# A change to a kernel

A Trainium2 kernel in raw Bass. Each change is traced through the code before it is run; then its result is given, and at the end why.

## The inputs

From the reference program:

~~~python
D_MODEL = 1024
BATCH = 1
SEQ = 1024
DEPTH = 1
HEAD_DIM = 64
A_HEADS = 8
B_HEADS = 8
IDX_HEADS = 8
IDX_DIM = 64
DILATED_PATTERNS = ((128, 1), (512, 4), (2048, 16))
TOPK_MAX = 256
D_A = A_HEADS * HEAD_DIM
D_B = B_HEADS * HEAD_DIM
D_FF = ((8 * D_MODEL + 767) // 768) * 256
ROPE_THETA = 10000.0
RMS_EPS = 1e-6
BLOCK = 128
ATTN_SCALE = HEAD_DIM ** -0.5
IDX_SCALE = (IDX_DIM ** -0.5) * (IDX_HEADS ** -0.5)
IN_SPLITS = (D_A, D_A, D_A, D_B, HEAD_DIM, HEAD_DIM, IDX_HEADS * IDX_DIM, IDX_DIM, IDX_HEADS, D_MODEL, D_MODEL)
IN_OFFSETS = tuple(int(o) for o in np.cumsum(IN_SPLITS)[:-1])
D_IN = int(sum(IN_SPLITS))
MLA_HEADS = 4
MLA_NOPE = 128
MLA_ROPE = 64
MLA_V = 128
Q_LORA = D_MODEL // 4
KV_LORA = D_MODEL // 8
MLA_QK = MLA_NOPE + MLA_ROPE
MLA_WIDTH = MLA_HEADS * MLA_V
DIFF_HEADS = 4
DIFF_D = 64
DIFF_V = 2 * DIFF_D
DIFF_QK_WIDTH = DIFF_HEADS * 2 * DIFF_D
DIFF_WIDTH = DIFF_HEADS * DIFF_V
MIX_WIDTH = MLA_WIDTH + DIFF_WIDTH
D_FF_2 = 4 * D_MODEL
def setup_inputs(seed=0):
    out = dict(first_inputs(seed))
    for name, value in second_inputs(seed + 1).items():
        if name != "x":
            out[name + "_2"] = value
    return out
def setup_inputs(seed=0):
    import zlib
    import numpy as np
    out = dict(_drawn_inputs(seed))
    spreads = {}
    factors = {'norm_mix': 4.861,
     'norm_ffn': 2.951,
     'attn_norm_w_2': 2.816,
     'q_a_norm_w_2': 8.0,
     'kv_a_norm_w_2': 8.0,
     'mla_q_norm_w_2': 8.0,
     'mla_k_norm_w_2': 8.0,
     'diff_q_norm_w_2': 5.674,
     'diff_k_norm_w_2': 6.226,
     'diff_out_norm_w_2': 41.178,
     'mlp_norm_w_2': 9.195}
    for name, (base, spread) in spreads.items():
        noise = np.random.default_rng([zlib.crc32(name.encode()), seed]).standard_normal(out[name].shape)
        drawn = base * np.exp(spread * noise) if base else spread * noise
        out[name] = __import__('jax').numpy.asarray(drawn.astype(out[name].dtype))
    for name, factor in factors.items():
        out[name] = (out[name] * factor).astype(out[name].dtype)
    return out
~~~

## The kernel

This version passes the check below. Parts that the changes do not touch are left out, as marked.

~~~python
from contextlib import ExitStack
import math
import numpy as np
import concourse.bass as bass
from concourse import mybir
F32 = mybir.dt.float32
F32R = mybir.dt.float32r
ACT = mybir.ActivationFunctionType
ALU = mybir.AluOpType
AX = mybir.AxisListType
P = 128
T = 1024
D = 1024
QT = T // P
DC = D // P
HALF = 512
CH = P * DC
HD = 64
TOPK = 256
D_FF = 2816
D_FF2 = 4096
EPS = 1e-6
ATTN_SCALE = HD ** -0.5
IDX_SCALE = (HD ** -0.5) * (8 ** -0.5)
MLA_QK = 192
MLA_SCALE = MLA_QK ** -0.5
LAM_INIT = 0.8 - 0.6 * math.exp(0.0)
MASKED = -1e30
UNREACHABLE = -3e38
TAKEN = -3.4e38
SPAN = 1920
QA, KA, VA, QB, KB, VB, QI, KI, WI, GA, GB = 0, 512, 1024, 1536, 2048, 2112, 2176, 2688, 2752, 2760, 3784
CQ, CKV, KR, DQ, DK, DV = 0, 256, 384, 448, 960, 1472
GAINS = {"mix": (0, 8), "ffn": (8, 8), "final": (16, 8), "attn2": (24, 8), "mlp2": (32, 8), "q_a": (40, 2),
# ... lines 35 to 57 left out
    def __init__(self, sem, known):
        self.sem, self.known, self.count = sem, known, 0
    def mark(self, *key, by=1):
        self.count += by
        self.known[key] = self.count
        return self.sem, by
    def at(self, *key):
        return self.sem, self.known.get(key, 1) if self.known is not None else 1
    def loop(self, *key, total):
        self.known[key] = self.count
        self.count += total
        return self.count - total
    def base(self, *key):
        return self.known.get(key, 0)
def emit(nc, known, a):
    ctx = ExitStack()
    with ctx:
        _emit(nc, ctx, known, a)
def _emit(nc, ctx, known, a):
    base0 = (nc.sbuf_base + 63) // 64 * 64
    def at(name, offset, shape, dt=F32):
        return nc.alloc_sbuf_tensor_at(name, shape, dt, offset=base0 + offset)
    K = 1024
    G1, G2, WB, M0, X0, R0 = 0, 64 * K, 128 * K, 152 * K, 152 * K + 7424, 184 * K + 7424
    g1h, g1l = at("g1_hi", G1, [P, DC, T], F32R), at("g1_lo", G1 + 32 * K, [P, DC, T], F32R)
# ... lines 83 to 88 left out
    ones = at("ones_sb", M0 + 4608, [P, P])
    blocks = at("blocks_sb", M0 + 5120, [P, P])
    causal = at("causal_sb", M0 + 5632, [P, P])
    gains = at("gains", M0 + 6144, [P, 58])
    eps_c = at("eps_c", M0 + 6400, [P, 1])
    lam_v = at("lam_v", M0 + 6464, [HD, 8])
    lam_e = at("lam_e", M0 + 6528, [P, 4])
    mn = at("mn", M0 + 6592, [P, 8])
# ... lines 97 to 100 left out
    tab = at("tab", M0 + 7104, [HD, 4])
# ... lines 102 to 117 left out
    acc_at = [sum(P * (j + 1) for j in range(i)) for i in range(QT + 1)]
    acc = at("idx_acc", G2 + 46 * K, [P, acc_at[QT]])
    xt = [at(f"xt{s}", G2 + 16 * K + 4 * K * s, [P, QT, P]) for s in range(DC)]
    xs = [at(f"xs{s}", G2 + 8 * K + 4 * K * s, [P, T]) for s in range(2)]
    gst_a = at("gst_a", X0 + 16 * K, [P, T])
    zb = at("rope_in", X0 + 20 * K, [P, T])
    gst_b = [at(f"gst_b{s}", R0 + 4 * K * s, [P, T]) for s in range(2)]
    abias = at("abias_sb", X0 + 24 * K, [P, T])
    vf = at("v_f", X0 + 28 * K, [P, T])
    oh = at("onehot_sb", G1, [HD, 2 * T])
    ohr = at("onehot_r", G1 + 8 * K, [HD, 2 * T], F32R)
    brow = [at(f"brow{s}", G1 + 16 * K + 8 * K * s, [P, 2 * T]) for s in range(2)]
    tabf, tabh = at("tab_full", G1 + 32 * K, [HD, P]), at("tab_hi", G1 + 33 * K, [HD, P], F32R)
    tabr = at("tab_parts", G1 + 34 * K, [HD, P], F32R)
    sgab = [at("sg_a", R0 + 8 * K, [P, T]), at("sg_b", R0 + 12 * K, [P, T])]
    ta, tb = at("t_a", R0, [P, T]), at("t_b", R0 + 4 * K, [P, T])
    NB = {"x": X0, "r": R0, "y": X0 + 16 * K}
# ... lines 135 to 150 left out
    sqr = [at(f"sqr{s}", G1 + 4 * K + 4 * K * s, [P, T]) for s in range(3)]
# ... lines 152 to 160 left out
    sqn = [at(f"sqn{s}", G1 + 16 * K + 4 * K * s, [P, T]) for s in range(2)]
# ... lines 162 to 166 left out
    big = [ctx.enter_context(nc.psum_tensor(f"big{s}", [P, T], F32)) for s in range(2)]
    tbank = [ctx.enter_context(nc.psum_tensor(f"tbank{s}", [P, HALF], F32)) for s in range(2)]
    obank = [ctx.enter_context(nc.psum_tensor(f"obank{s}", [P, HALF], F32)) for s in range(2)]
    def dram(name, shape):
        return nc.dram_tensor(name, shape, F32, kind="Internal").ap()
    x_spill = dram("x_spill", [DC, P, T])
    g_spill = dram("g_spill", [2 * DC, P, T])
    b_spill = dram("b_spill", [4, P * 2 * T])
    def sig(name):
        return Signal(ctx.enter_context(nc.semaphore(name)), known.setdefault(name, {}))
    w_in_dma = [sig(f"w_loaded{s}") for s in range(2)]
    s_whi, s_wlo = sig("w_hi_done"), sig("w_lo_done")
    s_big = sig("big_done")
    s_rel = sig("big_released")
    s_arel = sig("big_read_act")
    s_tb, s_te = sig("tbank_done"), sig("tbank_read")
    s_o, s_oe = sig("obank_done"), sig("obank_read")
    s_cst = [sig(f"const{n}") for n in range(4)]
    s_xl = [sig(f"x_loaded{s}") for s in range(DC)]
    s_sp = [sig(f"spilled{s}") for s in range(2)]
    s_bsp = [sig(f"bias_spilled{s}") for s in range(2)]
    s_bl = [sig(f"bias_loaded{s}") for s in range(2)]
    s_gsp = [sig(f"gate_spilled{s}") for s in range(2)]
# ... lines 190 to 193 left out
    s_nh, s_sq = sig("norm_hi"), sig("norm_square")
    s_nl = sig("norm_lo")
    s_ss = sig("squares_summed")
# ... lines 197 to 207 left out
    s_mm, s_msq = sig("max_prepared"), sig("head_squares")
# ... lines 209 to 212 left out
    def cols(w, c0, n=P, k0=0, kn=None):
        kn = w.shape[0] if kn is None else kn
        return w[k0:k0 + kn, c0:c0 + n].rearrange("(k p) m -> p k m", p=P)
    def raw(s, k, m, o=0):
        return w_raw[s][:, o:o + k * m].rearrange("p (k m) -> p k m", k=k)
    pieces = {}
    def std(name, w, c0, k0=0, kn=None):
        kn_ = w.shape[0] if kn is None else kn
        pieces[name] = lambda s: [(raw(s, kn_ // P, P), cols(w, c0, P, k0, kn_))]
    def mixed(name, w, parts):
        pieces[name] = lambda s: [(raw(s, DC, P)[:, :, m0:m0 + n], cols(w, c0, n)) for m0, c0, n in parts]
# ... lines 224 to 273 left out
    S = []
    add = lambda *x: S.append(x)
    for h in range(4):
        add("biasrow", h)
    add("lam")
    for j in range(DC):
        add("xin", j)
    add("rope", "qi0")
    add("ss", "mix")
    add("tables", "b1")
    add("rope", "qi1")
    add("kiwi")
    add("wi_t")
    add("idx", 0)
    add("rope", "qi2")
    add("idx", 1)
    add("rope", "qi3")
    add("idx", 2)
    add("lin", "va0")
    add("rope", "qa0")
    add("rope", "ka0")
    add("idx", 3)
# ... lines 296 to 299 left out
    def topk(us):
        n0 = len(rounds) - len(left)
        t = 0.0
        while left and t + cost(left[0][0]) / 2 < us:
            t += cost(left.pop(0)[0])
        n1 = len(rounds) - len(left)
        if n1 > n0:
            add("topk", n0, n1)
    def topk_until(tile):
        n0 = len(rounds) - len(left)
        while left and left[0][0] < tile:
            left.pop(0)
        n1 = len(rounds) - len(left)
        if n1 > n0:
            add("topk", n0, n1)
# ... lines 315 to 327 left out
            for f in filler.get(n, []):
                add(*f)
        return prev
    A_TOPK, B_TOPK, FILL_TOPK = 0.7, 1.5, 9.0
    add("v_t", "va0")
    carry = None
    gate = iter(range(16))
# ... lines 335 to 352 left out
    def mask_for(s):
        i = s[2]
        if i not in masked:
            masked.add(i)
            if i >= 2:
                topk_until(i + 1)
                add("mask", i)
# ... lines 360 to 402 left out
    mnorms = [(q, h) for h in range(4) for q in "qk"]
# ... lines 404 to 428 left out
    def chunk_of(stage, x):
        if stage in ("rope", "lin"):
            return x[0]
        if stage in ("kiwi", "kbvb", "uqr"):
            return stage
        if stage == "krope":
            return "kr"
        if stage == "gate":
            return f"ga{x[0]}" if x[0] < DC else f"gb{x[0] - DC}"
        if stage in ("up", "mh", "out"):
            return f"{stage}{x[0]}"
        return f"out2_{x[0]}" if stage == "out2" else None
# ... lines 441 to 444 left out
        elif stage in ("mlp1", "mlp2"):
# ... lines 446 to 449 left out
    W = {name: w for w, name in enumerate(order)}
    NW = len(order)
# ... lines 452 to 473 left out
    def keys(st, i):
        return P * (i + 1) if st["causal"] else T
    def tgroups(st):
        last = st["tiles"][1] if st["causal"] else QT - 1
        return [[k for k in (k0, k0 + 1) if k <= last] for k0 in range(0, last + 1, 2)]
# ... lines 479 to 500 left out
    def gst(j):
        return gst_b[j % 2] if j in gates_in_b else gst_a
    def nb_of(key):
        if key in ("q_a", "kv_a"):
            return nb["y"]
        if key == "attn2":
            return nb["f"]
        return nb["x" if key == "mix" else "r"]
    def ss_of(key):
        return sskv if key == "kv_a" else nb_of(key)["ss"]
    def root_of(key):
        return nb_of(key)["rt"]
    def r_of(key):
        return {"kv_a": rkv, "final": r_fin}.get(key, r_rep)
    def load_bias(sp, h):
        sp.wait_ge(*s_bsp[h % 2].at(h))
        rows = b_spill[h][127:127 + P * (2 * T - 1)].rearrange("(p m) -> p m", p=P)
        sp.dma_start(dbias[h % 2][:, :], rows[:, 0:SPAN]).then_inc(*s_bl[h % 2].mark(h, by=16))
    pair = {}
    block = ctx.enter_context(nc.Block())
    @block.tensor
    def _(pe):
        jobs = []
        tn, on, pn = [0], [0], [0]
        def take(key, by):
            n = len(jobs)
            if n >= 2:
                last, reader = jobs[n - 2]
                pe.wait_ge(*reader.at(*last))
            jobs.append((key, by))
            pair[key] = n % 2
            return big[n % 2]
        def passes(out, m, slot, terms):
            total = len(terms)
            for n, (col, hi, lo, ready) in enumerate(terms):
                if ready is not None:
                    pe.wait_ge(*ready)
                for q, (w, x) in enumerate(((w_hi, hi), (w_hi, lo), (w_lo, hi))):
                    for h in range(2):
                        ins = pe.matmul(out[0:m, HALF * h:HALF * h + HALF], w[slot][:, col:col + m],
                                        x[:, HALF * h:HALF * h + HALF], start=(n == 0 and q == 0),
                                        stop=(n == total - 1 and q == 2))
            return ins
        def weight_job(name, key, m, terms, by=s_rel, end=True):
            w = W[name]
            pe.wait_ge(s_wlo.sem, w + 1)
            out = take(key, by)
            passes(out, m, w % 2, terms).then_inc(*s_big.mark(*key))
            if end:
                s_big.known[("w", w)] = s_big.count
        def chunk_terms(xh, xl, n=DC, k0=0, ready=None, col=0):
            return [(col + P * k, xh[:, k0 + k, :], xl[:, k0 + k, :], ready(k) if ready else None) for k in range(n)]
        def full_product(key, by, terms):
            out = take(key, by)
            for h in range(2):
                for n, (w, x) in enumerate(terms):
                    ins = pe.matmul(out[:, HALF * h:HALF * h + HALF], w, x[:, HALF * h:HALF * h + HALF],
                                    start=n == 0, stop=n == len(terms) - 1)
            ins.then_inc(*s_big.mark(*key))
        def to_tokens(name, src, r0, m, ready, per_bank):
            pe.wait_ge(*ready)
            for b in range(QT // per_bank):
                if tn[0] >= 2:
                    pe.wait_ge(s_te.sem, tn[0] - 1)
                for q in range(per_bank):
                    i = per_bank * b + q
                    ins = pe.transpose(tbank[tn[0] % 2][:, m * q:m * q + m], src[r0:r0 + m, P * i:P * i + P],
                                       ident[r0:r0 + m, r0:r0 + m])
                ins.then_inc(*s_tb.mark("t", name, b))
                tn[0] += 1
        pe.wait_ge(*s_cst[0].at())
        pe.wait_ge(*s_mm.at("ones"))
        seen = set()
        def once(tag, *waits):
            if tag not in seen:
                seen.add(tag)
                for w in waits:
                    pe.wait_ge(*w)
        for stage, *x in S:
            if stage == "biasrow":
                h, = x
                pe.wait_ge(*s_mm.at("tabr", h))
                for q in range(2):
                    out = take(("br", h, q), s_rel)
                    for b in range(2):
                        ins = pe.matmul(out[:, HALF * b:HALF * b + HALF], tabr[:, :],
                                        ohr[:, T * q + HALF * b:T * q + HALF * b + HALF], start=True, stop=True)
                    ins.then_inc(*s_big.mark("br", h, q))
            elif stage == "lam":
                pe.wait_ge(*s_mm.at("lamp"))
                out = take(("lam",), s_arel)
                pe.matmul(out[:, 0:2], ones[0:HD, :], lam_v[:, 4:6], start=True, stop=True).then_inc(*s_big.mark("lam"))
            elif stage == "xin":
                j, = x
                pe.wait_ge(*s_xl[j].at("xin", j))
                out = take(("xin", j), s_rel)
                for i in range(QT):
                    ins = pe.transpose(out[:, P * i:P * i + P], xt[j][:, i, :], ident[:, :])
                ins.then_inc(*s_big.mark("xin", j))
            elif stage == "ss":
                key, = x
                n = {"q_a": 2, "kv_a": 1}.get(key, DC)
                pe.wait_ge(*s_ss.at(key, n - 1))
                full_product(("ss", key), s_rel if key == "attn2" else s_arel, [(ones[:, :], ss_of(key)[:, :])])
            elif stage in ("rope", "lin"):
# ... lines 606 to 766 left out
            elif stage == "dnorm":
                which, h = x
                pe.wait_ge(*s_msq.at(which, h))
                sq = nb["y"]["sq"][0 if which == "dq" else 1]
                full_product(("dnorm", which, h), s_arel, [(blocks[:, :], sq[:, :])])
            elif stage == "donorm":
                h, = x
                pe.wait_ge(*s_msq.at("do", h))
                full_product(("donorm", h), s_arel, [(ones[:, :], nb["y"]["ss"][:, :])])
            elif stage == "uqr":
# ... lines 777 to 785 left out
                weight_job(f"mh{h}", ("mh", h, "v"), P, kv(1))
            elif stage == "mn1":
                which, h = x
                pe.wait_ge(*s_msq.at(which, h))
                r = HD * (h % 2)
                n = mnorms.index((which, h))
                rope_sq = sqr[h // 2 if which == "q" else 2]
                out = take(("mn", which, h), s_arel)
                for b in range(2):
                    c = slice(HALF * b, HALF * b + HALF)
                    pe.matmul(out[:, c], ones[:, :], sqn[n % 2][:, c], start=True, stop=False)
                    ins = pe.matmul(out[:, c], ones[r:r + HD, :], rope_sq[r:r + HD, c], start=False, stop=True)
                ins.then_inc(*s_big.mark("mn", which, h))
            elif stage == "yout":
                j, = x
                pe.wait_ge(*s_rel.at("mlp2", j))
# ... lines 802 to 806 left out
    def _(act):
        tn, pn, rn = [0], [0], [0]
        pt_log = []
        def split(w):
            if w >= NW:
                return
            act.wait_ge(*w_in_dma[w % 2].at(w))
            if w >= 2:
                act.wait_ge(*s_big.at("w", w - 2))
            act.activation(w_hi[w % 2][:, :], w_raw[w % 2][:, :], ACT.Copy).then_inc(*s_whi.mark(w))
        def norm(key, j, xj, ready, gain, dest, free=(), scale=1.0):
            act.wait_ge(*ready)
            for f in free:
                act.wait_ge(*f)
            g = GAINS[gain][0] + j
            n = nb_of(key)
            if dest is not None:
                act.activation(dest, xj, ACT.Copy, scale=gains[:, g:g + 1]).then_inc(*s_nh.mark(key, j))
            if j >= 2:
                act.wait_ge(*s_ss.at(key, j - 2))
            act.activation(n["sq"][j % 2][:, :], xj, ACT.Square, scale=scale).then_inc(*s_sq.mark(key, j))
        def read_bank(key, dest, width, free=()):
            act.wait_ge(*s_tb.at(*key))
            for f in free:
                act.wait_ge(*f)
            src = tbank[tn[0] % 2][:, 0:width]
            if len(dest.shape) == 3:
                src = src.rearrange("p (i m) -> p i m", i=dest.shape[1])
            act.activation(dest, src, ACT.Copy).then_inc(*s_te.mark(*key))
            tn[0] += 1
        def root(key, mean, dest, free=(), final=None):
            final = dest if final is None else final
            if rt_log:
                act.wait_ge(*s_r.at(*rt_log[-1]))
            rt_log.append(key)
            act.wait_ge(*s_big.at(*key))
            for f in free:
                act.wait_ge(*f)
            act.activation(dest, big[pair[key]][:, :], ACT.Ln, scale=mean, bias=eps_c[:, :]).then_inc(*s_arel.mark(*key))
            act.wait_ge(*s_arel.at(*key))
            act.activation(final, dest, ACT.Exp, scale=-0.5).then_inc(*s_r.mark(*key))
        def exp_ln_tables():
            act.preload_act_table_set("natural_log_exp_and_others")
        swap_log, rt_log = [], []
        def take_out(key, rows):
            act.wait_ge(*s_big.at(*key))
            if swap_log:
                act.wait_ge(*s_swap.at(*swap_log[-1]))
                act.wait_ge(*(s_hn if swap_log[-1] in (("kiwi",), ("kbvb",)) else s_cos).at(*swap_log[-1]))
            act.activation(zb[0:rows, :], big[pair[key]][0:rows, :], ACT.Copy).then_inc(*s_arel.mark(*key))
            swap_log.append(key)
        exps = []
        def exp_next():
            if exps:
                key, p, c = exps.pop(0)
                act.wait_ge(*s_rel.at(*key))
                act.activation(p, p, ACT.Exp, scale=-1.0, bias=mn[:, c:c + 1], accum_out=sm[:, c:c + 1]).then_inc(*s_ex.mark(*key))
        act.wait_ge(*s_cst[1].at())
        act.wait_ge(*s_mm.at("ones"))
        split(0)
        for stage, *x in S:
# ... lines 868 to 874 left out
                take_out((x[0],), P)
            elif stage in ("kiwi", "kbvb"):
                take_out((stage,), HD + 8 if stage == "kiwi" else P)
            if stage == "lam":
                act.wait_ge(*s_big.at("lam"))
                act.activation(lam_e[:, 0:2], big[pair[("lam",)]][:, 0:2], ACT.Exp).then_inc(*s_arel.mark("lam"))
            elif stage == "xin":
                j, = x
                norm("mix", j, xs[j % 2][:, :], s_rel.at("xin", j), "mix", g1h[:, j, :],
                     [s_bsp[0].at(2), s_bsp[1].at(3)] if j == 0 else [])
            elif stage == "ss" and x[0] == "attn2":
                t, u = nb["r"]["sq"]
                act.wait_ge(*s_rel.at("ss", "attn2"))
                act.activation(u[:, :], t[:, :], ACT.Ln, scale=1 / D, bias=eps_c[:, :]).then_inc(*s_arel.mark("ln", "attn2"))
                act.wait_ge(*s_arel.at("ln", "attn2"))
                act.activation(u[:, :], u[:, :], ACT.Exp, scale=-0.5).then_inc(*s_r.mark("ss", "attn2"))
            elif stage == "ss":
                key, = x
# ... lines 893 to 1054 left out
    def _(dve):
        def step(ins, *key):
            ins.then_inc(*s_dv.mark(*key))
            dve.wait_ge(s_dv.sem, s_dv.count)
        rot_log = []
        on = [0]
        def rope(key, z, rows, ready):
            if rot_log:
                dve.wait_ge(*s_rot.at(*rot_log[-1]))
            dve.wait_ge(*ready)
            rot_log.append(key)
            dve.tensor_tensor(rot1[0:rows, :], z[0:rows, :], cosr[0:rows, :], ALU.mult).then_inc(*s_cos.mark(*key))
        def norm_lo(key, j, xj, gain, hi, lo):
            g = GAINS[gain][0] + j
            dve.wait_ge(*s_nh.at(key, j))
            dve.scalar_tensor_tensor(out=lo, in0=xj, scalar=gains[:, g:g + 1], in1=hi.bitcast(F32), op0=ALU.mult,
                                     op1=ALU.subtract).then_inc(*s_nl.mark(key, j))
        def scaled(key, dest, ps, r, *free):
            dve.wait_ge(*s_big.at(*key))
            for f in free:
                dve.wait_ge(*f)
            dve.tensor_tensor(dest, ps, r, ALU.mult).then_inc(*s_rel.mark(*key))
        dve.memset(ones[:, :], 1.0)
        dve.memset(eps_c[:, :], EPS).then_inc(*s_mm.mark("ones"))
        dve.wait_ge(*s_cst[0].at())
        dve.wait_ge(*s_cst[1].at())
        dve.wait_ge(*s_mm.at("ones"))
        g = GAINS["dout"][0]
        step(dve.tensor_scalar(gains[:, g:g + 1], gains[:, g:g + 1], 1.0 - LAM_INIT, None, ALU.mult), "gain")
        g, ga, gb = (GAINS[n][0] for n in ("both", "final", "attn2"))
        step(dve.tensor_tensor(gains[:, g:g + DC], gains[:, ga:ga + DC], gains[:, gb:gb + DC], ALU.mult), "gains")
        acc_seen = set()
        for stage, *x in S:
            if stage == "biasrow":
                h, = x
                if h:
                    dve.wait_ge(*s_big.at("br", h - 1, 1))
                else:
                    dve.tensor_copy(ohr[:, :], oh[:, :])
                step(dve.tensor_scalar(tabf[:, :], ones[0:HD, :], tab[:, h:h + 1], 1.0 / ATTN_SCALE, ALU.mult, ALU.mult), "tf", h)
                step(dve.tensor_copy(tabh[:, :], tabf[:, :]), "th", h)
                dve.tensor_copy(tabr[0:32, :], tabf[0:32, :])
                dve.tensor_tensor(tabr[32:HD, :], tabf[32:HD, :], tabh[32:HD, :].bitcast(F32),
                                  ALU.subtract).then_inc(*s_mm.mark("tabr", h))
                for q in range(2):
                    dve.wait_ge(*s_big.at("br", h, q))
                    if h >= 2 and q == 0:
                        dve.wait_ge(*s_bsp[h % 2].at(h - 2))
                    dve.tensor_copy(brow[h % 2][:, T * q:T * q + T], big[pair[("br", h, q)]][:, :]).then_inc(*s_rel.mark("br", h, q))
            elif stage == "lam":
                dve.tensor_tensor(lam_v[:, 4:6], lam_v[:, 0:4:2], lam_v[:, 1:4:2], ALU.mult).then_inc(*s_mm.mark("lamp"))
                dve.wait_ge(*s_arel.at("lam"))
                dve.scalar_tensor_tensor(out=lam_e[:, 2:3], in0=lam_e[:, 1:2], scalar=LAM_INIT, in1=lam_e[:, 0:1],
                                         op0=ALU.subtract, op1=ALU.subtract).then_inc(*s_fin.mark("lam"))
            elif stage == "xin":
                j, = x
                dve.wait_ge(*s_big.at("xin", j))
                if j >= 2:
                    dve.wait_ge(*s_sp[j % 2].at("xin", j - 2))
                    dve.wait_ge(*s_sq.at("mix", j - 2))
                    dve.wait_ge(*s_nl.at("mix", j - 2))
                dve.tensor_copy(xs[j % 2][:, :], big[pair[("xin", j)]][:, :]).then_inc(*s_rel.mark("xin", j))
                norm_lo("mix", j, xs[j % 2][:, :], "mix", g1h[:, j, :], g1l[:, j, :])
            elif stage == "ss":
                key, = x
                t, u = nb["r"]["sq"]
# ... lines 1121 to 1123 left out
                elif key == "attn2":
                    dve.wait_ge(*s_big.at("ss", key))
                    dve.tensor_tensor(t[:, :], big[pair[("ss", key)]][:, :], t[:, :], ALU.mult).then_inc(*s_rel.mark("ss", key))
                    dve.wait_ge(*s_r.at("ss", key))
                    step(dve.tensor_tensor(r_rep[:, :], r_fin[:, :], u[:, :], ALU.mult), "r of both")
# ... lines 1129 to 1374 left out
            elif stage == "x1":
                j, = x
                gcol = GAINS["final"][0] + j
                xj = xres[:, j, :]
                dve.wait_ge(*s_sq.at("attn2", j))
                dve.scalar_tensor_tensor(out=xj, in0=xj, scalar=gains[:, gcol:gcol + 1], in1=r_fin[:, :], op0=ALU.mult,
                                         op1=ALU.mult).then_inc(*s_hn.mark("x1", j))
# ... lines 1382 to 1391 left out
                gcol = GAINS[gain][0]
                dve.scalar_tensor_tensor(out=z, in0=z, scalar=gains[:, gcol:gcol + 1], in1=rt[:, :], op0=ALU.mult,
                                         op1=ALU.mult).then_inc(*s_hn.mark(*out))
            elif stage == "mn2":
                which, h = x
                r = HD * (h % 2)
                dve.wait_ge(*s_r.at("mn", which, h))
                z = (mqn if which == "q" else mkn)[h][:, :]
                g = GAINS[f"m{which}_n"][0]
# ... lines 1401 to 1406 left out
            elif stage == "yout":
                j, = x
                dve.wait_ge(*s_big.at("yout", j))
                if j >= 2:
                    dve.wait_ge(*s_out[j % 2].at(j - 2))
                dve.tensor_copy(yst[j % 2][:, :, :].rearrange("p i m -> p (i m)"), big[pair[("yout", j)]][:, :]).then_inc(*s_rel.mark("yout", j))
    @block.gpsimd
    def _(pool):
        def split(w):
            if w >= NW:
                return
            s = w % 2
            pool.wait_ge(s_whi.sem, w + 1)
            pool.tensor_tensor(w_lo[s][:, :], w_raw[s][:, :], w_hi[s][:, :].bitcast(F32), ALU.subtract).then_inc(*s_wlo.mark(w))
        def add_squares(key, j):
            n = nb_of(key)
            pool.wait_ge(*s_sq.at(key, j))
            sq = n["sq"][j % 2][:, :]
            if j == 0:
                ins = pool.tensor_copy(ss_of(key)[:, :], sq)
            else:
                pool.wait_ge(*s_ss.at(key, j - 1))
                ins = pool.tensor_tensor(ss_of(key)[:, :], ss_of(key)[:, :], sq, ALU.add)
            ins.then_inc(*s_ss.mark(key, j))
        def rope_add(key, dest, rows, free):
            pool.wait_ge(*s_swap.at(*key))
            pool.wait_ge(*s_cos.at(*key))
            pool.tensor_tensor(rot2[0:rows, :], rot2[0:rows, :], sinr[0:rows, :], ALU.mult).then_inc(*s_sin.mark(*key))
            pool.wait_ge(*s_sin.at(*key))
            for f in free:
                pool.wait_ge(*f)
            pool.tensor_tensor(dest[0:rows, :], rot1[0:rows, :], rot2[0:rows, :], ALU.add).then_inc(*s_rot.mark(*key))
        split(0)
        for stage, *x in S:
# ... lines 1441 to 1454 left out
            elif stage == "uqr":
                for pr in range(2):
                    rope_add(("uqr", pr), mqr[pr], P, [])
            elif stage == "up":
                j, = x
                pool.wait_ge(*s_mgh.at("m", j))
                pool.tensor_tensor(g1l[:, j, :], ta[:, :], g1h[:, j, :].bitcast(F32), ALU.subtract).then_inc(*s_mgl.mark("m", j))
            elif stage in ("out", "out2"):
                add_squares("ffn" if stage == "out" else "mlp2", x[0])
# ... lines 1464 to 1466 left out
            elif stage in ("mlp1", "mlp2"):
                one = stage == "mlp1"
                for gi, (f0, fn) in enumerate(groups1 if one else groups2):
# ... lines 1470 to 1501 left out
                    else:
                        s_wlo.count += DC
                        with pool.Fori(0, DC // 2, 1) as i:
                            for u in range(2):
                                sl = (w0 + u + 1) % 2
                                pool.wait_ge(s_whi.sem, i * 2 + (w1 + u + 2))
                                pool.tensor_tensor(w_lo[sl][:, :], w_raw[sl][:, :], w_hi[sl][:, :].bitcast(F32),
                                                   ALU.subtract).then_inc(s_wlo.sem, 1)
    @block.sync
    def _(sp):
        def load(w):
            if w >= NW:
                return
            if w >= 2:
                sp.wait_ge(s_wlo.sem, w - 1)
            w_in_dma[w % 2].known[("before", w)] = w_in_dma[w % 2].count
            for dst, src in pieces[order[w]](w % 2):
                sp.dma_start(dst, src).then_inc(*w_in_dma[w % 2].mark(w, by=16))
        def column(name, col, rows, src, n=1):
            sp.dma_start(gains[rows[0]:rows[1], col:col + n], src, allow_slow_non_contiguous=True).then_inc(*s_cst[1].mark(by=16))
        swap_log = []
        def swap(key, z, rows, ready):
            sp.wait_ge(*ready)
            if swap_log:
                sp.wait_ge(*s_rot.at(*swap_log[-1]))
            for b in range(0, rows, 32):
                e = b + 32 if b % HD == 0 else b - 32
                sp.dma_start(rot2[b:b + 32, :], z[e:e + 32, :]).then_inc(*s_swap.mark(*key, by=16))
            swap_log.append(key)
        def x_tile(j):
            sp.dma_start(xt[j][:, :, :], a["x"][0].rearrange("(i p) d -> p i d", p=P)[:, :, P * j:P * j + P]).then_inc(
                *s_xl[j].mark("xin", j, by=16))
        sp.dma_start(ident[:, :], a["ident"]).then_inc(*s_cst[0].mark(by=16))
        for r in (0, 32):
            sp.dma_start(oh[r:r + 32, :], a["onehot"]).then_inc(*s_cst[0].mark(by=16))
            sp.dma_start(tab[r:r + 32, :], a["rel_bias_2"]).then_inc(*s_cst[0].mark(by=16))
        for j in range(DC):
            x_tile(j)
        for n, v in enumerate(("lambda_q1_2", "lambda_k1_2", "lambda_q2_2", "lambda_k2_2")):
            sp.dma_start(lam_v[:, n:n + 1], a[v].rearrange("a d -> d a"), allow_slow_non_contiguous=True).then_inc(*s_cst[1].mark(by=16))
        for name, v in (("mix", "norm_mix"), ("ffn", "norm_ffn"), ("final", "norm_final"), ("attn2", "attn_norm_w_2"),
                        ("mlp2", "mlp_norm_w_2"), ("q_a", "q_a_norm_w_2"), ("kv_a", "kv_a_norm_w_2"), ("dout", "diff_out_norm_w_2")):
            vec = a[v] if len(a[v].shape) == 1 else a[v][0]
            column(name, GAINS[name][0], (0, P), vec.rearrange("(j p) -> p j", p=P), GAINS[name][1])
# ... lines 1546 to 1550 left out
            v = f"diff_{q}_norm_w_2"
            for r in (0, HD):
                column("", GAINS[f"d{q}"][0], (r, r + HD), a[v][0].rearrange("(p j) -> p j", j=1))
        load(0)
        load(1)
        for t, n in ((cosr, "cos_t"), (sinr, "sin_t")):
            sp.dma_start(t[:, :], a[n]).then_inc(*s_tabl.mark("b1", by=16))
        for t, n in ((abias, "abias"), (causal, "causal"), (blocks, "blocks")):
            sp.dma_start(t[:, :], a[n]).then_inc(*s_cst[2].mark(by=16))
        for stage, *x in S:
            if chunk_of(stage, x):
# ... lines 1562 to 1570 left out
                    swap(("uqr", pr), krz, P, s_rel.at("uqr", pr))
            if stage == "biasrow":
                h, = x
                for q in range(2):
                    sp.wait_ge(*s_rel.at("br", h, q))
                sp.dma_start(b_spill[h].rearrange("(p m) -> p m", p=P), brow[h % 2][:, :]).then_inc(*s_bsp[h % 2].mark(h, by=16))
            elif stage == "xin":
                j, = x
                sp.wait_ge(*s_rel.at("xin", j))
                sp.dma_start(x_spill[j], xs[j % 2][:, :]).then_inc(*s_sp[j % 2].mark("xin", j, by=16))
            elif stage in ("kiwi", "kbvb"):
                buf = kib if stage == "kiwi" else kbb
                sp.wait_ge(*s_rot.at(stage))
# ... lines 1584 to 1587 left out
                sp.dma_start(g_spill[j], gst(j)[:, :]).then_inc(*s_gsp[j % 2].mark(j, by=16))
            elif stage == "ysplit":
                sp.wait_ge(*s_yl.at(DC - 1))
                for n in range(2):
                    sp.wait_ge(*s_gsp[n].at(2 * DC - 2 + n))
                    sp.wait_ge(*s_sp[n].at("xin", DC - 2 + n))
                for n in range(2):
                    sp.dma_start(sgab[n][:, :], g_spill[DC * n]).then_inc(*s_gl[n].mark(0, by=16))
                sp.dma_start(xres[:, :, :], x_spill.rearrange("j p t -> p j t")).then_inc(*s_xres.mark("out", by=16))
            elif stage == "up":
                j, = x
# ... lines 1599 to 1664 left out
_INS = ["x", "norm_mix", "w_in", "w_up_a", "w_up_b", "w_out", "norm_ffn", "w_gate", "w_up", "w_down", "norm_final",
# ... lines 1666 to 1668 left out
def kernel(**inputs):
# ... lines 1670 to 1674 left out
    for _ in range(2):
        nc = _bacc.Bacc("TRN2", target_bir_lowering=False, num_devices=1)
        a = {n: nc.dram_tensor(f"in_{n}", v.shape, F32, kind="ExternalInput").ap() for n, v in arrays.items()}
        a["out"] = nc.dram_tensor("out_0", (1, T, D), F32, kind="ExternalOutput").ap()
# ... lines 1679 to 1682 left out
~~~

## The check

Each version is built for the chip and then run in the instruction-level simulator with its race detector on. The run must end, and the outputs must be finite and agree with the reference within bounds. A version can fail by a data race, a semaphore race, a deadlock, NaN or inf, wrong values, a read of memory that it has not written, or a refusal by the build. The simulator fills memory that was never written with NaN and refuses most reads of bytes that still belong to an earlier tile.

## Change 1, to the kernel above

~~~diff
--- before.py
+++ after.py
@@ -118,7 +118,7 @@
     acc_at = [sum(P * (j + 1) for j in range(i)) for i in range(QT + 1)]
     acc = at("idx_acc", G2 + 46 * K, [P, acc_at[QT]])
     xt = [at(f"xt{s}", G2 + 16 * K + 4 * K * s, [P, QT, P]) for s in range(DC)]
-    xs = [at(f"xs{s}", G2 + 8 * K + 4 * K * s, [P, T]) for s in range(2)]
+    xs = [at(f"xs{s}", G2 + 4 * K * s, [P, T]) for s in range(3)]
     gst_a = at("gst_a", X0 + 16 * K, [P, T])
     zb = at("rope_in", X0 + 20 * K, [P, T])
     gst_b = [at(f"gst_b{s}", R0 + 4 * K * s, [P, T]) for s in range(2)]
@@ -127,8 +127,8 @@
     oh = at("onehot_sb", G1, [HD, 2 * T])
     ohr = at("onehot_r", G1 + 8 * K, [HD, 2 * T], F32R)
     brow = [at(f"brow{s}", G1 + 16 * K + 8 * K * s, [P, 2 * T]) for s in range(2)]
-    tabf, tabh = at("tab_full", G1 + 32 * K, [HD, P]), at("tab_hi", G1 + 33 * K, [HD, P], F32R)
-    tabr = at("tab_parts", G1 + 34 * K, [HD, P], F32R)
+    tabf, tabh = at("tab_full", G1 + 32 * K, [HD, 4 * P]), at("tab_hi", G1 + 34 * K, [HD, 4 * P], F32R)
+    tabr = at("tab_parts", G1 + 36 * K, [HD, 4 * P], F32R)
     sgab = [at("sg_a", R0 + 8 * K, [P, T]), at("sg_b", R0 + 12 * K, [P, T])]
     ta, tb = at("t_a", R0, [P, T]), at("t_b", R0 + 4 * K, [P, T])
     NB = {"x": X0, "r": R0, "y": X0 + 16 * K}
@@ -183,6 +183,7 @@
     s_o, s_oe = sig("obank_done"), sig("obank_read")
     s_cst = [sig(f"const{n}") for n in range(4)]
     s_xl = [sig(f"x_loaded{s}") for s in range(DC)]
+    s_xsp = [sig(f"x_spilled{s}") for s in range(3)]
     s_sp = [sig(f"spilled{s}") for s in range(2)]
     s_bsp = [sig(f"bias_spilled{s}") for s in range(2)]
     s_bl = [sig(f"bias_loaded{s}") for s in range(2)]
@@ -275,7 +276,6 @@
     add = lambda *x: S.append(x)
     for h in range(4):
         add("biasrow", h)
-    add("lam")
     for j in range(DC):
         add("xin", j)
     add("rope", "qi0")
@@ -283,13 +283,14 @@
     add("tables", "b1")
     add("rope", "qi1")
     add("kiwi")
+    add("lam")
+    add("rope", "qi2")
     add("wi_t")
     add("idx", 0)
-    add("rope", "qi2")
+    add("rope", "qi3")
     add("idx", 1)
-    add("rope", "qi3")
+    add("lin", "va0")
     add("idx", 2)
-    add("lin", "va0")
     add("rope", "qa0")
     add("rope", "ka0")
     add("idx", 3)
@@ -328,7 +329,7 @@
             for f in filler.get(n, []):
                 add(*f)
         return prev
-    A_TOPK, B_TOPK, FILL_TOPK = 0.7, 1.5, 9.0
+    A_TOPK, B_TOPK, FILL_TOPK = 0.4, 2.0, 8.5
     add("v_t", "va0")
     carry = None
     gate = iter(range(16))
@@ -579,11 +580,11 @@
         for stage, *x in S:
             if stage == "biasrow":
                 h, = x
-                pe.wait_ge(*s_mm.at("tabr", h))
+                pe.wait_ge(*s_mm.at("tabr"))
                 for q in range(2):
-                    out = take(("br", h, q), s_rel)
+                    out = take(("br", h, q), s_arel if q else s_rel)
                     for b in range(2):
-                        ins = pe.matmul(out[:, HALF * b:HALF * b + HALF], tabr[:, :],
+                        ins = pe.matmul(out[:, HALF * b:HALF * b + HALF], tabr[:, P * h:P * h + P],
                                         ohr[:, T * q + HALF * b:T * q + HALF * b + HALF], start=True, stop=True)
                     ins.then_inc(*s_big.mark("br", h, q))
             elif stage == "lam":
@@ -786,16 +787,8 @@
                 weight_job(f"mh{h}", ("mh", h, "v"), P, kv(1))
             elif stage == "mn1":
                 which, h = x
-                pe.wait_ge(*s_msq.at(which, h))
-                r = HD * (h % 2)
-                n = mnorms.index((which, h))
-                rope_sq = sqr[h // 2 if which == "q" else 2]
-                out = take(("mn", which, h), s_arel)
-                for b in range(2):
-                    c = slice(HALF * b, HALF * b + HALF)
-                    pe.matmul(out[:, c], ones[:, :], sqn[n % 2][:, c], start=True, stop=False)
-                    ins = pe.matmul(out[:, c], ones[r:r + HD, :], rope_sq[r:r + HD, c], start=False, stop=True)
-                ins.then_inc(*s_big.mark("mn", which, h))
+                pe.wait_ge(*s_mm.at("mn", which, h))
+                full_product(("mn", which, h), s_arel, [(ones[:, :], sqn[mnorms.index((which, h)) % 2][:, :])])
             elif stage == "yout":
                 j, = x
                 pe.wait_ge(*s_rel.at("mlp2", j))
@@ -861,7 +854,6 @@
                 key, p, c = exps.pop(0)
                 act.wait_ge(*s_rel.at(*key))
                 act.activation(p, p, ACT.Exp, scale=-1.0, bias=mn[:, c:c + 1], accum_out=sm[:, c:c + 1]).then_inc(*s_ex.mark(*key))
-        act.wait_ge(*s_cst[1].at())
         act.wait_ge(*s_mm.at("ones"))
         split(0)
         for stage, *x in S:
@@ -875,12 +867,20 @@
                 take_out((x[0],), P)
             elif stage in ("kiwi", "kbvb"):
                 take_out((stage,), HD + 8 if stage == "kiwi" else P)
-            if stage == "lam":
+            if stage == "biasrow":
+                h, = x
+                act.wait_ge(*s_big.at("br", h, 1))
+                if h >= 2:
+                    act.wait_ge(*s_bsp[h % 2].at(h - 2))
+                act.activation(brow[h % 2][:, T:2 * T], big[pair[("br", h, 1)]][:, :], ACT.Copy).then_inc(*s_arel.mark("br", h, 1))
+            elif stage == "lam":
                 act.wait_ge(*s_big.at("lam"))
                 act.activation(lam_e[:, 0:2], big[pair[("lam",)]][:, 0:2], ACT.Exp).then_inc(*s_arel.mark("lam"))
             elif stage == "xin":
                 j, = x
-                norm("mix", j, xs[j % 2][:, :], s_rel.at("xin", j), "mix", g1h[:, j, :],
+                if j == 0:
+                    act.wait_ge(*s_cst[1].at())
+                norm("mix", j, xs[j % 3][:, :], s_rel.at("xin", j), "mix", g1h[:, j, :],
                      [s_bsp[0].at(2), s_bsp[1].at(3)] if j == 0 else [])
             elif stage == "ss" and x[0] == "attn2":
                 t, u = nb["r"]["sq"]
@@ -1077,44 +1077,46 @@
         dve.memset(ones[:, :], 1.0)
         dve.memset(eps_c[:, :], EPS).then_inc(*s_mm.mark("ones"))
         dve.wait_ge(*s_cst[0].at())
-        dve.wait_ge(*s_cst[1].at())
         dve.wait_ge(*s_mm.at("ones"))
-        g = GAINS["dout"][0]
-        step(dve.tensor_scalar(gains[:, g:g + 1], gains[:, g:g + 1], 1.0 - LAM_INIT, None, ALU.mult), "gain")
-        g, ga, gb = (GAINS[n][0] for n in ("both", "final", "attn2"))
-        step(dve.tensor_tensor(gains[:, g:g + DC], gains[:, ga:ga + DC], gains[:, gb:gb + DC], ALU.mult), "gains")
         acc_seen = set()
         for stage, *x in S:
             if stage == "biasrow":
                 h, = x
-                if h:
-                    dve.wait_ge(*s_big.at("br", h - 1, 1))
-                else:
+                if h == 0:
                     dve.tensor_copy(ohr[:, :], oh[:, :])
-                step(dve.tensor_scalar(tabf[:, :], ones[0:HD, :], tab[:, h:h + 1], 1.0 / ATTN_SCALE, ALU.mult, ALU.mult), "tf", h)
-                step(dve.tensor_copy(tabh[:, :], tabf[:, :]), "th", h)
-                dve.tensor_copy(tabr[0:32, :], tabf[0:32, :])
-                dve.tensor_tensor(tabr[32:HD, :], tabf[32:HD, :], tabh[32:HD, :].bitcast(F32),
-                                  ALU.subtract).then_inc(*s_mm.mark("tabr", h))
-                for q in range(2):
-                    dve.wait_ge(*s_big.at("br", h, q))
-                    if h >= 2 and q == 0:
-                        dve.wait_ge(*s_bsp[h % 2].at(h - 2))
-                    dve.tensor_copy(brow[h % 2][:, T * q:T * q + T], big[pair[("br", h, q)]][:, :]).then_inc(*s_rel.mark("br", h, q))
+                    for n in range(4):
+                        ins = dve.tensor_scalar(tabf[:, P * n:P * n + P], ones[0:HD, :], tab[:, n:n + 1], 1.0 / ATTN_SCALE, ALU.mult, ALU.mult)
+                    step(ins, "tf")
+                    step(dve.tensor_copy(tabh[:, :], tabf[:, :]), "th")
+                    dve.tensor_copy(tabr[0:32, :], tabf[0:32, :])
+                    dve.tensor_tensor(tabr[32:HD, :], tabf[32:HD, :], tabh[32:HD, :].bitcast(F32),
+                                      ALU.subtract).then_inc(*s_mm.mark("tabr"))
+                dve.wait_ge(*s_big.at("br", h, 0))
+                if h >= 2:
+                    dve.wait_ge(*s_bsp[h % 2].at(h - 2))
+                dve.tensor_copy(brow[h % 2][:, 0:T], big[pair[("br", h, 0)]][:, :]).then_inc(*s_rel.mark("br", h, 0))
             elif stage == "lam":
+                dve.wait_ge(*s_cst[3].at())
+                g = GAINS["dout"][0]
+                step(dve.tensor_scalar(gains[:, g:g + 1], gains[:, g:g + 1], 1.0 - LAM_INIT, None, ALU.mult), "gain")
+                g, ga, gb = (GAINS[n][0] for n in ("both", "final", "attn2"))
+                step(dve.tensor_tensor(gains[:, g:g + DC], gains[:, ga:ga + DC], gains[:, gb:gb + DC], ALU.mult), "gains")
                 dve.tensor_tensor(lam_v[:, 4:6], lam_v[:, 0:4:2], lam_v[:, 1:4:2], ALU.mult).then_inc(*s_mm.mark("lamp"))
                 dve.wait_ge(*s_arel.at("lam"))
                 dve.scalar_tensor_tensor(out=lam_e[:, 2:3], in0=lam_e[:, 1:2], scalar=LAM_INIT, in1=lam_e[:, 0:1],
                                          op0=ALU.subtract, op1=ALU.subtract).then_inc(*s_fin.mark("lam"))
             elif stage == "xin":
                 j, = x
+                if j == 0:
+                    dve.wait_ge(*s_cst[1].at())
                 dve.wait_ge(*s_big.at("xin", j))
-                if j >= 2:
-                    dve.wait_ge(*s_sp[j % 2].at("xin", j - 2))
-                    dve.wait_ge(*s_sq.at("mix", j - 2))
-                    dve.wait_ge(*s_nl.at("mix", j - 2))
-                dve.tensor_copy(xs[j % 2][:, :], big[pair[("xin", j)]][:, :]).then_inc(*s_rel.mark("xin", j))
-                norm_lo("mix", j, xs[j % 2][:, :], "mix", g1h[:, j, :], g1l[:, j, :])
+                if j >= 3:
+                    dve.wait_ge(*s_xsp[(j - 3) % 3].at("xin", j - 3))
+                    dve.wait_ge(*s_sq.at("mix", j - 3))
+                    dve.wait_ge(*s_nl.at("mix", j - 3))
+                dve.tensor_copy(xs[j % 3][:, :], big[pair[("xin", j)]][:, :]).then_inc(*s_rel.mark("xin", j))
+                for i in ([j - 1] if j else []) + ([j] if j == DC - 1 else []):
+                    norm_lo("mix", i, xs[i % 3][:, :], "mix", g1h[:, i, :], g1l[:, i, :])
             elif stage == "ss":
                 key, = x
                 t, u = nb["r"]["sq"]
@@ -1392,6 +1394,12 @@
                 gcol = GAINS[gain][0]
                 dve.scalar_tensor_tensor(out=z, in0=z, scalar=gains[:, gcol:gcol + 1], in1=rt[:, :], op0=ALU.mult,
                                          op1=ALU.mult).then_inc(*s_hn.mark(*out))
+            elif stage == "mn1":
+                which, h = x
+                r = slice(HD * (h % 2), HD * (h % 2) + HD)
+                z, rope_sq = sqn[mnorms.index((which, h)) % 2], sqr[h // 2 if which == "q" else 2]
+                dve.wait_ge(*s_msq.at(which, h))
+                dve.tensor_tensor(z[r, :], z[r, :], rope_sq[r, :], ALU.add).then_inc(*s_mm.mark("mn", which, h))
             elif stage == "mn2":
                 which, h = x
                 r = HD * (h % 2)
@@ -1517,8 +1525,8 @@
             w_in_dma[w % 2].known[("before", w)] = w_in_dma[w % 2].count
             for dst, src in pieces[order[w]](w % 2):
                 sp.dma_start(dst, src).then_inc(*w_in_dma[w % 2].mark(w, by=16))
-        def column(name, col, rows, src, n=1):
-            sp.dma_start(gains[rows[0]:rows[1], col:col + n], src, allow_slow_non_contiguous=True).then_inc(*s_cst[1].mark(by=16))
+        def column(name, col, rows, src, n=1, done=s_cst[3]):
+            sp.dma_start(gains[rows[0]:rows[1], col:col + n], src, allow_slow_non_contiguous=True).then_inc(*done.mark(by=16))
         swap_log = []
         def swap(key, z, rows, ready):
             sp.wait_ge(*ready)
@@ -1535,11 +1543,14 @@
         for r in (0, 32):
             sp.dma_start(oh[r:r + 32, :], a["onehot"]).then_inc(*s_cst[0].mark(by=16))
             sp.dma_start(tab[r:r + 32, :], a["rel_bias_2"]).then_inc(*s_cst[0].mark(by=16))
+        column("mix", GAINS["mix"][0], (0, P), a["norm_mix"][0].rearrange("(j p) -> p j", p=P), DC, s_cst[1])
         for j in range(DC):
             x_tile(j)
+        load(0)
+        load(1)
         for n, v in enumerate(("lambda_q1_2", "lambda_k1_2", "lambda_q2_2", "lambda_k2_2")):
-            sp.dma_start(lam_v[:, n:n + 1], a[v].rearrange("a d -> d a"), allow_slow_non_contiguous=True).then_inc(*s_cst[1].mark(by=16))
-        for name, v in (("mix", "norm_mix"), ("ffn", "norm_ffn"), ("final", "norm_final"), ("attn2", "attn_norm_w_2"),
+            sp.dma_start(lam_v[:, n:n + 1], a[v].rearrange("a d -> d a"), allow_slow_non_contiguous=True).then_inc(*s_cst[3].mark(by=16))
+        for name, v in (("ffn", "norm_ffn"), ("final", "norm_final"), ("attn2", "attn_norm_w_2"),
                         ("mlp2", "mlp_norm_w_2"), ("q_a", "q_a_norm_w_2"), ("kv_a", "kv_a_norm_w_2"), ("dout", "diff_out_norm_w_2")):
             vec = a[v] if len(a[v].shape) == 1 else a[v][0]
             column(name, GAINS[name][0], (0, P), vec.rearrange("(j p) -> p j", p=P), GAINS[name][1])
@@ -1551,8 +1562,6 @@
             v = f"diff_{q}_norm_w_2"
             for r in (0, HD):
                 column("", GAINS[f"d{q}"][0], (r, r + HD), a[v][0].rearrange("(p j) -> p j", j=1))
-        load(0)
-        load(1)
         for t, n in ((cosr, "cos_t"), (sinr, "sin_t")):
             sp.dma_start(t[:, :], a[n]).then_inc(*s_tabl.mark("b1", by=16))
         for t, n in ((abias, "abias"), (causal, "causal"), (blocks, "blocks")):
@@ -1571,13 +1580,13 @@
                     swap(("uqr", pr), krz, P, s_rel.at("uqr", pr))
             if stage == "biasrow":
                 h, = x
-                for q in range(2):
-                    sp.wait_ge(*s_rel.at("br", h, q))
+                sp.wait_ge(*s_rel.at("br", h, 0))
+                sp.wait_ge(*s_arel.at("br", h, 1))
                 sp.dma_start(b_spill[h].rearrange("(p m) -> p m", p=P), brow[h % 2][:, :]).then_inc(*s_bsp[h % 2].mark(h, by=16))
             elif stage == "xin":
                 j, = x
                 sp.wait_ge(*s_rel.at("xin", j))
-                sp.dma_start(x_spill[j], xs[j % 2][:, :]).then_inc(*s_sp[j % 2].mark("xin", j, by=16))
+                sp.dma_start(x_spill[j], xs[j % 3][:, :]).then_inc(*s_xsp[j % 3].mark("xin", j, by=16))
             elif stage in ("kiwi", "kbvb"):
                 buf = kib if stage == "kiwi" else kbb
                 sp.wait_ge(*s_rot.at(stage))
@@ -1588,9 +1597,10 @@
                 sp.dma_start(g_spill[j], gst(j)[:, :]).then_inc(*s_gsp[j % 2].mark(j, by=16))
             elif stage == "ysplit":
                 sp.wait_ge(*s_yl.at(DC - 1))
+                for n in range(3):
+                    sp.wait_ge(*s_xsp[(DC - 3 + n) % 3].at("xin", DC - 3 + n))
                 for n in range(2):
                     sp.wait_ge(*s_gsp[n].at(2 * DC - 2 + n))
-                    sp.wait_ge(*s_sp[n].at("xin", DC - 2 + n))
                 for n in range(2):
                     sp.dma_start(sgab[n][:, :], g_spill[DC * n]).then_inc(*s_gl[n].mark(0, by=16))
                 sp.dma_start(xres[:, :, :], x_spill.rearrange("j p t -> p j t")).then_inc(*s_xres.mark("out", by=16))
~~~

### Trace

1. The hunks in order.
- `xs`: two tiles at G2+8K..16K become three at G2+0..12K.
- `tabf`, `tabh`, `tabr`: widened to 512 columns at G1+32K, 34K and 36K.
- New `s_xsp[0..2]`.
- S: "lam" goes behind "kiwi"; "qi2" and "qi3" move before "idx" 0 and 1, and "va0" before "idx" 2. The topk constants change.
- - PE: biasrow waits for "tabr", and q=1 is released by `s_arel`; mn1 becomes one product.
- ACT: start wait dropped, copy of the odd half of brow added, `s_cst[1]` waited at xin 0, `xs[j % 3]`.
- DVE: table preparation done once, gains moved to lam, xin lags norm_lo by one, mn1 gains an add.
- SP: `column` defaults to `s_cst[3]`, mix gain and weight loads move earlier, spills signal `s_xsp`, ysplit waits for three.

2. Table bytes. 512 fp32 are 2 KiB, so the ranges are 32..34K, 34..36K and 36..38K. `brow` ends at 16+16=32K, so nothing touches it. `g1l[:, 0, :]` is 32..36K and `g1l[:, 1, :]` is 36..40K. Could norm_lo overwrite `tabr` while PE reads it? norm_lo(0) is issued in xin 1, after `dve.wait_ge(*s_big.at("xin", 1))`. PE matmuls complete in program order, and the last br matmul precedes xin 0. This closes.

3. Table arithmetic. Four `tensor_scalar` write columns 0..127 through 384..511, and only the last carries `step(ins, "tf")`. The Trainium skill's TensorE page describes the VectorE queue as strict FIFO, and each output has its own columns, so the one wait covers all four. `tabr[:, P * h:P * h + P]` picks head h. The F32R tiles are written by DVE, and `tabh` is read through bitcast as earlier. The two SBUF inputs both start at partition 32, so quadrants agree. `ohr` is copied before "tabr" is marked. `s_mm` values are ones=1, tabr=2, lamp=3 among the printed early marks.

4. biasrow jobs. Jobs 0..7 are (0,0),(0,1)...(3,1). Job 2 waits on job 0 through `s_rel`; job 3 on job 1 through `s_arel`; xin 0 is job 8 and waits on (3,0), xin 1 on (3,1) by ACT. DVE reads big0 and ACT big1, different banks. For h=2 both engines wait `s_bsp[0].at(0)`=16 before writing `brow[0]`. That spill was issued only after both halves' signals. The h=3 trip is the same on `s_bsp[1]`. Is there a start cycle, since ACT runs `split(0)` first? `load(0)` has no wait for w<2 and is issued before the SP stage loop. No cycle.

5. ACT overwrites oh, ohr and brow with `g1h`. Norm 0 waits `s_rel.at("xin", 0)`, which follows PE's last br and DVE's copy of `oh`; it also waits for bsp at 2 and 3. Those keys survive. Gains: the mix column is loaded on `s_cst[1]` and waited for by both ACT and DVE at j=0.

6. Three-slot xin.
- j=0: slot 0 is written, no norm_lo.
- j=1: slot 1, then norm_lo(0), which needs `s_nh` 0; ACT has rel 0, so it proceeds.
- j=3: slot 0 waits for spill, square and norm_lo of tile 0; norm_lo(0) was issued at j=1.
- j=4: slot 1 waits on tile 1, whose norm_lo was issued at j=2.
- j=7: slot 1 after tile 4, then norm_lo(6) and norm_lo(7).

ACT's square of j waits for `s_ss` of j-2, which only needs POOL. PE waits for rel of j-2. Spill values are 16 per use of a slot, and tile 3's spill follows its rel, hence tile 0's completion. No two spills share a semaphore in flight. Every key has a mark.

7. Who next writes G2+0..12K? The last residents are tiles 6 (slot 0), 7 (slot 1) and 5 (slot 2). Reads by ACT and DVE precede later DVE work. The spill DMAs are different: after xin the printed waits on them are only those at ysplit. The early consumers' buffers and rope_dest are left out, so whether a first writer of G2+0..8K is ordered after these spills cannot be read. The old spills of tiles 6 and 7 from 8..16K likewise had only ysplit's printed waits, but that closes nothing for the new bytes. This stays open. The tail of a spill could race with a rope destination there.

8. `s_sp`. Its xin marks are gone. Both printed xin waits on it are replaced, in DVE and at ysplit. An unseen wait on `s_sp.at("xin", ...)` would hang through the default 1; none is printed. At ysplit the indices are DC-3+n = 5,6,7, slots 2,1... corrected here: 5%3=2, 6%3=0, 7%3=1. Each is the last of its slot, so all eight spills are covered before xres reads.

9. lam's new place. DVE waits `s_cst[3].at()`; the printed marks are the lambda and column DMAs, issued before SP's stage loop without waits. Any left-out mark on that signal is unseen. `lam_v` and gains are then safe. PE waits lamp, then `take` waits for the job two before, released without DVE's lam. ACT takes kiwi first: this needs swap qi1 and cos qi1, both due before lam. ACT then evaluates lam and DVE continues. No cycle. ffn, final and attn2 gains are read in stages far later, behind DVE signals that follow this wait. lam's ACT read of big and the next job's write are ordered by `s_arel`.

10. qi2 before idx 0. If qi2's destination reuses qi0's slot, POOL waits for idx 0; PE's qi2 product needs only ACT's take_out to release a bank, and take_out waits for swap and cos of kiwi. PE can reach idx 0. DVE's qi2 multiply waits for rot of kiwi, not of qi2. qi3's DVE multiply waits for rot qi2, which follows idx 0 in this order. The printed lines show no cycle; POOL's wait for qi2's destination is left out.

11. mn1. Formerly 128 rows of sqn plus rows r..r+63 of rope_sq were summed. Now `z[r, :]` gains `rope_sq[r, :]` on those rows, then ones sums all 128: the same value up to rounding. For h=1, r=64 in both inputs, same quadrant. DVE waits `s_msq`, marks `s_mm`, PE waits that. The n%2 choice matches in both. PE's completed product still comes after the last read of both tiles, so existing reuse waits on it keep holding.

12. Moved DMA calls. `column("mix", ..., DC, s_cst[1])` matches the parameter order; n=8 equals GAINS mix. `load(0)` before the remaining columns has no dependency. The topk constants only regroup rounds, while `topk_until(i + 1)` still precedes each mask.

13. Weighing. All printed handshakes close; the riskiest new access is the reuse of G2+0..8K after the last spills, closed in the printed code only from ysplit on by `s_xsp`. The second risk is a left-out user of `s_sp` or `s_cst[3]`. Neither is shown to fail. The forecast is a pass, with a data race as the main alternative.

Verdict before the run: it passes the check (chance of passing: 66 in 100).

### Result

The version passed the check.

## Why change 1 passed

A near version failed with a semaphore race:

~~~text
SemaphoreRace: SP (I-17413) increments semaphore 123:spilled0 from 16 to 32 and is not ordered after DVE (I-12861)'s wait for it >= 16, which can be met by SP (I-17409) (incremented it to 16) and also by this update: on hardware the wait may pass after either.
~~~

From that version to this one (the hunks that bear on the fault; 3 others are left out):

~~~diff
--- before.py
+++ after.py
@@ -184,4 +184,5 @@
     s_cst = [sig(f"const{n}") for n in range(4)]
     s_xl = [sig(f"x_loaded{s}") for s in range(DC)]
+    s_xsp = [sig(f"x_spilled{s}") for s in range(3)]
     s_sp = [sig(f"spilled{s}") for s in range(2)]
     s_bsp = [sig(f"bias_spilled{s}") for s in range(2)]
@@ -1111,5 +1112,5 @@
                 dve.wait_ge(*s_big.at("xin", j))
                 if j >= 3:
-                    dve.wait_ge(*s_sp[(j - 3) % 2].at("xin", j - 3))
+                    dve.wait_ge(*s_xsp[(j - 3) % 3].at("xin", j - 3))
                     dve.wait_ge(*s_sq.at("mix", j - 3))
                     dve.wait_ge(*s_nl.at("mix", j - 3))
@@ -1586,5 +1587,5 @@
                 j, = x
                 sp.wait_ge(*s_rel.at("xin", j))
-                sp.dma_start(x_spill[j], xs[j % 3][:, :]).then_inc(*s_sp[j % 2].mark("xin", j, by=16))
+                sp.dma_start(x_spill[j], xs[j % 3][:, :]).then_inc(*s_xsp[j % 3].mark("xin", j, by=16))
             elif stage in ("kiwi", "kbvb"):
                 buf = kib if stage == "kiwi" else kbb
@@ -1597,7 +1598,8 @@
             elif stage == "ysplit":
                 sp.wait_ge(*s_yl.at(DC - 1))
+                for n in range(3):
+                    sp.wait_ge(*s_xsp[(DC - 3 + n) % 3].at("xin", DC - 3 + n))
                 for n in range(2):
                     sp.wait_ge(*s_gsp[n].at(2 * DC - 2 + n))
-                    sp.wait_ge(*s_sp[n].at("xin", DC - 2 + n))
                 for n in range(2):
                     sp.dma_start(sgab[n][:, :], g_spill[DC * n]).then_inc(*s_gl[n].mark(0, by=16))
~~~

The place most easily broken is the reuse of an `xs` slot. With three slots, DVE waits for the spill of tile j-3, just before it writes tile j. The passing version signals with `s_xsp[j % 3].mark("xin", j, by=16)`. The next increment of `s_xsp[0]` after tile 0 is therefore tile 3's. SP issues it only after `s_rel.at("xin", 3)`, which DVE raises after its wait for tile 0.

The near version kept `s_sp[j % 2]` with three slots. Tile 2's spill raises `spilled0` from 16 to 32 and needs only `s_rel.at("xin", 2)`. DVE's wait for tile 0 stands later, in xin 3, so nothing orders that increment after the wait, and no printed wait orders it after tile 0's increment either. In the message, I-17409 is likely tile 0's spill, I-17413 tile 2's, and I-12861 DVE's wait in xin 3.

The original kernel was protected by waiting at distance 2: DVE passed its wait for tile 0 before it released tile 2.

The rule comes from the message: an increment that could also meet a wait must be ordered after it, or after the increments that the wait counts. The DMA page gives the chip side: a DMA's 16 increments come from engines that finish independently, so two DMAs in flight on one semaphore can fill each other's count. The near version on a chip: not run.

The trace in hindsight. The forecast was right. Step 6 decided it: "tile 3's spill follows its rel, hence tile 0's completion".
Step 1, "xin lags norm_lo by one": reversed, `norm_lo` runs on tile j-1.
Step 10, "take_out waits for swap and cos of kiwi": after kiwi the code picks `s_hn`, not `s_cos`.
Step 10, "rot qi2, which follows idx 0 in this order": the qi2 stage now stands before idx 0, so this holds only if POOL's left-out wait for qi2's destination makes the rotation wait for idx 0.
Step 2 asks about `tabr` but argues from `norm_lo(0)`, which writes 32..36K; `tabr` at 36..38K is overwritten by `norm_lo(1)` in xin 2, later still.
Steps 7, 8, 9 and 10 rested partly on left-out lines. The pass settles for the checker the doubts about G2+0..8K, `s_sp`, `s_cst[3]` and the idx order.

To carry over. When a staging ring of DMA spills grows from two slots to three, check that the completion semaphores rotate with the same modulus, so that the next increment of each is issued only after the wait for the earlier one has passed, or else that it is ordered after the earlier increment itself.
